# A change to a kernel

A Trainium2 kernel in Tile. Each change is traced through the code before it is run; then its result is given, and at the end why.

## The inputs

From the reference program:

~~~python
D_MODEL = 1024
BATCH = 1
SEQ = 512
DEPTH = 2
DEC_BATCH = 1
DEC_SEQ = 32
PAST_LEN = 512
CHUNK = 64
D_CONV = 1024
CONV_W = 3
N_HEADS = 16
QK_NOPE = 64
QK_ROPE = 32
V_HEAD = 64
Q_LORA = 384
KV_LORA = 256
D_FF = 2816
ROPE_THETA = 10000.0
EPS = 1e-6
Q_BLOCK = 128
ATTN_SCALE = (QK_NOPE + QK_ROPE) ** -0.5
NEG_INF = -1e30
D_IN = 3 * D_CONV + Q_LORA + KV_LORA + QK_ROPE + 2 * D_MODEL
kernel_name = "hybrid_shortconv_mla_stream_step"
_drawn_inputs = setup_inputs
def setup_inputs(seed: int = 0) -> dict:
    key = jax.random.key(seed)
    ks = jax.random.split(key, 24)
    f32 = jnp.float32
    def nrm(k, shape, scale):
        return jax.random.normal(k, shape, f32) * scale
    def gain(k, n):
        return 1.0 + 0.05 * jax.random.normal(k, (DEPTH, n), f32)
    return {
        "x_prompt": nrm(ks[0], (BATCH, SEQ, D_MODEL), 1.0),
        "x_sample": nrm(ks[1], (DEC_BATCH, DEC_SEQ, D_MODEL), 1.0),
        "state_conv": nrm(ks[2], (DEPTH, DEC_BATCH, CONV_W - 1, D_CONV), 1.0),
        "cache_ckv": nrm(ks[3], (DEPTH, DEC_BATCH, PAST_LEN, KV_LORA), 1.0),
        "cache_krope": nrm(ks[4], (DEPTH, DEC_BATCH, PAST_LEN, QK_ROPE), 1.0),
        "w_in": nrm(ks[5], (DEPTH, D_MODEL, D_IN), D_MODEL ** -0.5),
        "norm_attn_pre": gain(ks[6], D_MODEL),
        "norm_attn_post": gain(ks[7], D_MODEL),
        "norm_q": gain(ks[8], Q_LORA),
        "norm_kv": gain(ks[9], KV_LORA),
        "w_uq": nrm(ks[10], (DEPTH, Q_LORA, N_HEADS * (QK_NOPE + QK_ROPE)), Q_LORA ** -0.5),
        "w_ukv": nrm(ks[11], (DEPTH, KV_LORA, N_HEADS * (QK_NOPE + V_HEAD)), KV_LORA ** -0.5),
        "conv_w": nrm(ks[12], (DEPTH, CONV_W, D_CONV), CONV_W ** -0.5),
        "w_conv_out": nrm(ks[13], (DEPTH, D_CONV, D_MODEL), D_CONV ** -0.5),
        "w_attn_out": nrm(ks[14], (DEPTH, N_HEADS * V_HEAD, D_MODEL), (N_HEADS * V_HEAD) ** -0.5),
        "w_merge": nrm(ks[15], (DEPTH, D_MODEL, D_MODEL), D_MODEL ** -0.5),
        "norm_ffn_pre": gain(ks[16], D_MODEL),
        "norm_ffn_post": gain(ks[17], D_MODEL),
        "w_gate_up": nrm(ks[18], (DEPTH, D_MODEL, 2 * D_FF), D_MODEL ** -0.5),
        "w_down": nrm(ks[19], (DEPTH, D_FF, D_MODEL), D_FF ** -0.5),
    }
def setup_inputs(seed=0):
    import zlib
    import numpy as np
    out = dict(_drawn_inputs(seed))
    spreads = {}
    factors = {'norm_q': 7.212}
    for name, (base, spread) in spreads.items():
        noise = np.random.default_rng([zlib.crc32(name.encode()), seed]).standard_normal(out[name].shape)
        drawn = base * np.exp(spread * noise) if base else spread * noise
        out[name] = __import__('jax').numpy.asarray(drawn.astype(out[name].dtype))
    for name, factor in factors.items():
        out[name] = (out[name] * factor).astype(out[name].dtype)
    return out
~~~

## The kernel

This version passes the check below.

~~~python
from contextlib import ExitStack
import concourse.bass as bass
import concourse.tile as tile
from concourse import mybir
from concourse._compat import with_exitstack
F32 = mybir.dt.float32
F32R = mybir.dt.float32r
I32 = mybir.dt.int32
AF = mybir.ActivationFunctionType
ALU = mybir.AluOpType
AX = mybir.AxisListType
P = 128
NL = 2
T = 544
TH = 272
NP = 512
NS = 32
PB = NP - TH
NC = 8
FFC = 22
EPS = 1e-6
QSCALE2 = 96.0
GO = {"attn_pre": 0, "attn_post": 8, "ffn_pre": 16, "ffn_post": 24, "q": 32, "kv": 35, "conv": 37}
NG = 61
TB3 = (0, 128, 144)
SHUF = [(i + 16) % 32 for i in range(32)]
@with_exitstack
def kernel_body(
    ctx: ExitStack,
    tc: tile.TileContext,
    x0: bass.AP,
    hist: bass.AP,
    gains: bass.AP,
    rope: bass.AP,
    ident_d: bass.AP,
    mask_d: bass.AP,
    ckv_n: bass.AP,
    ckv_t: bass.AP,
    krope_t: bass.AP,
    w_in: bass.AP,
    w_a: bass.AP,
    w_b: bass.AP,
    w_mix: bass.AP,
    w_gu: bass.AP,
    w_dn: bass.AP,
    w_ukt: bass.AP,
    w_uv: bass.AP,
    y_out: bass.AP,
    conv_out: bass.AP,
    ckv_out: bass.AP,
    kr_out: bass.AP,
):
    nc = tc.nc
    pe, dve, act, pool = nc.tensor, nc.vector, nc.scalar, nc.gpsimd
    const = ctx.enter_context(tc.tile_pool(name="const", bufs=1))
    rawp = ctx.enter_context(tc.tile_pool(name="rawp", bufs=1))
    wp = ctx.enter_context(tc.tile_pool(name="wp", bufs=1))
    bp = ctx.enter_context(tc.tile_pool(name="bp", bufs=17))
    tp = ctx.enter_context(tc.tile_pool(name="tp", bufs=6))
    sp = ctx.enter_context(tc.tile_pool(name="sp", bufs=6))
    psp = ctx.enter_context(tc.tile_pool(name="psp", bufs=1, space=bass.MemoryType.PSUM))
    dramp = ctx.enter_context(tc.tile_pool(name="dramp", bufs=1, space=bass.MemoryType.DRAM))
    uid = [0]
    def nm(s):
        uid[0] += 1
        return f"{s}_{uid[0]}"
    def blk(shape, dt=F32, s="b"):
        return bp.tile(shape, dt, tag="b", name=nm(s))
    def tmp(shape, dt=F32, s="t"):
        return tp.tile(shape, dt, tag="t", name=nm(s))
    def small(shape, dt=F32, s="s"):
        return sp.tile(shape, dt, tag="s", name=nm(s))
    def tiny(shape, s="y"):
        return sp.tile(shape, F32, tag="y", name=nm(s), bufs=16)
    wide = [False]
    turn = [0]
    cnt = {}
    def ring(key, n):
        cnt[key] = cnt.get(key, -1) + 1
        return f"{key}{cnt[key] % n}"
    def bank(tag):
        t = ring(tag, {"d": 3, "s": 2, "t": 2, "v": 1}[tag])
        return psp.tile([P, 512], F32, tag=t, name=nm("ps_" + t))
    def psd(n=512):
        tag = "d"
        if wide[0]:
            tag = "dstdstd"[turn[0] % 7]
            turn[0] += 1
        return bank(tag)[:, :n]
    def f32(ap):
        return ap.bitcast(F32)
    ident = const.tile([P, P], F32, name="ident")
    ones = const.tile([P, P], F32, name="ones")
    cosT = const.tile([P, T], F32, name="cosT")
    sinT = const.tile([P, T], F32, name="sinT")
    gn = const.tile([P, NL, NG], F32, name="gn")
    histt = const.tile([P, NL, NC, 2], F32, name="histt")
    nc.gpsimd.dma_start(ident, ident_d)
    nc.gpsimd.dma_start(gn, gains)
    dve.memset(ones, 1.0)
    x_mid = [dramp.tile([2, P, NC, TH], F32, name=f"x_mid{l}") for l in range(NL)]
    x_end = dramp.tile([2, P, NC, TH], F32, name="x_end")
    def g(l, key, c):
        return gn[:, l, GO[key] + c : GO[key] + c + 1]
    def split(hi, lo, src, eng_hi=None):
        act.copy(hi, src)
        dve.tensor_sub(lo, src, f32(hi))
    def prep(src, width, big=False):
        raw = rawp.tile([P, 1024], F32, tag=ring("raw", 2), name=nm("raw"))
        nc.sync.dma_start(raw[:, :width], src)
        w = blk([P, 2, 1024], F32R, "w") if big else wp.tile([P, 2, 1024], F32R, tag=ring("w", 3), name=nm("w"))
        split(w[:, 0, :width], w[:, 1, :width], raw[:, :width])
        return w
    def mm3(ps, whi, wlo, xhi, xlo, first, last):
        pe.matmul(ps, lhsT=wlo, rhs=xhi, start=first, stop=False)
        pe.matmul(ps, lhsT=whi, rhs=xlo, start=False, stop=False)
        pe.matmul(ps, lhsT=whi, rhs=xhi, start=False, stop=last)
    def dense(ps, w, rhs, nk, off=0, k0=0, first=True, last=True):
        for k in range(nk):
            o = off + k * P
            mm3(ps, w[:, 0, o : o + P], w[:, 1, o : o + P], rhs[0][:, k0 + k, :], rhs[1][:, k0 + k, :],
                first and k == 0, last and k == nk - 1)
    class Acc:
        def __init__(self):
            self.t = None
            self.q = []
        def square(self, src):
            sq = small([P, TH], s="sq")
            act.activation(sq, src, AF.Square)
            self.q.append(sq)
        def merge(self):
            sq = self.q.pop(0)
            if self.t is None:
                self.t = sq
            else:
                n = small([P, TH], s="acc")
                dve.tensor_add(n, self.t, sq)
                self.t = n
        def add(self, src):
            self.square(src)
            self.merge()
    def rsqrt_cols(accs):
        n = 3 * len(accs)
        ps = psd(n)
        v = tiny([P, 12], "v")[:, :n]
        for i, (acc, scale, eps) in enumerate(accs):
            for b, o in enumerate(TB3):
                pe.matmul(ps[:, 3 * i + b : 3 * i + b + 1], lhsT=acc.t[:, o : o + P], rhs=ones[:, 0:1], start=True, stop=True)
        for i, (acc, scale, eps) in enumerate(accs):
            dve.tensor_scalar(v[:, 3 * i : 3 * i + 3], ps[:, 3 * i : 3 * i + 3], scale, eps, op0=ALU.mult, op1=ALU.add)
        y = tiny([P, 12], "y")[:, :n]
        t = tiny([P, 12], "t")[:, :n]
        dve.tensor_scalar(y.bitcast(I32), v.bitcast(I32), -0.5, float(0x5F3759DF), op0=ALU.mult, op1=ALU.add)
        for _ in range(3):
            dve.tensor_mul(t, y, y)
            dve.scalar_tensor_tensor(t, t, -0.5, v, op0=ALU.mult, op1=ALU.mult)
            dve.scalar_tensor_tensor(y, t, 1.5, y, op0=ALU.add, op1=ALU.mult)
        out = []
        for i in range(len(accs)):
            d = small([P, TH], s="dg")
            for b, (o, a) in enumerate(((0, 0), (P, 0), (2 * P, 112))):
                dve.tensor_scalar_mul(d[:, o : min(o + P, TH)], ident[:, a:P], y[:, 3 * i + b : 3 * i + b + 1])
            out.append(d)
        return out
    def bcast(d, tag="v"):
        ps = bank(tag)[:, :TH]
        for o in (0, P, 2 * P):
            e = min(o + P, TH)
            pe.matmul(ps[:, o:e], lhsT=ones, rhs=d[:, o:e], start=True, stop=True)
        return ps
    FS = 1.0 / (NC * P)
    def stages(n, *fs):
        for t in range(n + len(fs) - 1):
            for d, f in enumerate(fs):
                if 0 <= t - d < n:
                    f(t - d)
    def norm_split(l, key, src, r, dst):
        hi = blk([P, NC, TH], F32R, "hh")
        lo = blk([P, NC, TH], F32R, "hl")
        t = {}
        def scale(c):
            t[c] = small([P, TH], s="hf")
            dve.scalar_tensor_tensor(t[c], src[:, c, :], g(l, key, c), r, op0=ALU.mult, op1=ALU.mult)
            act.copy(hi[:, c, :], t[c])
        def low(c):
            dve.tensor_sub(lo[:, c, :], t[c], f32(hi[:, c, :]))
        stages(NC, scale, low)
        dst.append((hi, lo))
    def post_chain(l, post_key, pre_l, pre_key, m, acc, xb, x_dst, dst):
        d = rsqrt_cols([(acc, FS, EPS)])[0]
        yield
        yield
        r = bcast(d)
        acc2 = Acc()
        ys = {}
        def scale(c):
            ys[c] = small([P, TH], s="y_")
            dve.scalar_tensor_tensor(ys[c], m[:, c, :], g(l, post_key, c), r, op0=ALU.mult, op1=ALU.mult)
        def resid(c):
            dve.tensor_add(xb[:, c, :], ys[c], xb[:, c, :])
            if pre_key is None and c % 2:
                nc.sync.dma_start(x_dst[:, c - 1 : c + 1, :], xb[:, c - 1 : c + 1, :])
            if pre_key is not None:
                acc2.square(xb[:, c, :])
        stages(NC, scale, resid, *([lambda c: acc2.merge()] if pre_key is not None else []))
        if pre_key is None:
            return
        nc.gpsimd.dma_start(x_dst, xb)
        for _ in range(3):
            yield
        d = rsqrt_cols([(acc2, FS, EPS)])[0]
        yield
        yield
        r = bcast(d)
        norm_split(pre_l, pre_key, xb, r, dst)
    chains = []
    def step():
        for ch in list(chains):
            if next(ch, 0) == 0:
                chains.remove(ch)
    def drain():
        while chains:
            step()
    def rope_apply(xr):
        sh = tmp([P, T], s="sh")
        dve.stream_shuffle(sh, xr, SHUF)
        dve.tensor_mul(sh, sh, sinT)
        dve.tensor_mul(xr, xr, cosT)
        dve.tensor_add(xr, xr, sh)
    h = []
    wide[0] = True
    for hf in range(2):
        xb = blk([P, NC, TH], F32, "x0")
        acc = Acc()
        for q in range(4):
            (nc.sync, nc.scalar)[q % 2].dma_start(xb[:, 2 * q : 2 * q + 2, :], x0[hf][:, 2 * q : 2 * q + 2, :])
        for c in range(NC):
            acc.add(xb[:, c, :])
        d = rsqrt_cols([(acc, FS, EPS)])[0]
        norm_split(0, "attn_pre", xb, bcast(d), h)
    nc.gpsimd.dma_start(cosT, rope[0])
    nc.gpsimd.dma_start(sinT, rope[1])
    nc.gpsimd.dma_start(histt, hist)
    for l in range(NL):
        wide[0] = True
        def win_tiles(ms, run=1, big=False):
            ms = list(ms)
            for a in range(0, len(ms), run):
                ws = {}
                for hf in range(2):
                    for m in ms[a : a + run]:
                        if m not in ws:
                            ws[m] = prep(w_in[l, m], 1024, big)
                        if hf >= len(h):
                            drain()
                        ps = psd(TH)
                        dense(ps, ws[m], h[hf], NC)
                        yield m, hf, ps
        lat = [blk([P, 5, TH], F32, "lat") for _ in range(2)]
        kr = tmp([P, T], s="kr")
        accq = [Acc(), Acc()]
        acck = [Acc(), Acc()]
        for m, hf, ps in win_tiles(range(6), 6, True):
            if m < 5:
                act.copy(lat[hf][:, m, :], ps)
                (accq if m < 3 else acck)[hf].add(ps)
            else:
                act.copy(kr[:, hf * TH : (hf + 1) * TH], ps)
            step()
        wide[0] = False
        slot = [blk([P, 4, NP], F32R, f"slot{i}") for i in range(2)]
        mrow = (96, 32)
        for i in range(2):
            nc.gpsimd.dma_start(slot[i][mrow[i] : mrow[i] + 32, :, :], mask_d.bitcast(F32R))
        kra = blk([P, 2, 1056], F32R, "kra")
        krs = kra[:, :, 0:T]
        qbd = kra[:, :, T : T + NP].rearrange("p x (r c) -> p x r c", r=4)
        pool.memset(f32(qbd), 0.0)
        qsn = const.tile([P, 8, 64], F32, tag="qsn", name=nm("qsn"))
        pool.memset(qsn, 0.0)
        krc = tmp([P, NP], s="krc")
        nc.gpsimd.dma_start(krc, krope_t[l])
        z = [blk([P, NC, TH], F32, "z") for _ in range(2)]
        ncv = const.tile([P, NC, 4], F32, name=f"ncv{l}")
        def conv_units():
            for i in range(NC):
                ue = tmp([P, NP + NS + 4], s="ue")
                pool.memset(ue[:, 0:2], 0.0)
                pool.tensor_copy(ue[:, NP + 2 : NP + 4], histt[:, l, i, :])
                cs = {}
                for m, hf, ps in win_tiles([6 + 3 * i]):
                    cs[hf] = small([P, TH], s="cs")
                    act.copy(cs[hf], ps)
                    yield
                for m, hf, ps in win_tiles([7 + 3 * i]):
                    if hf == 0:
                        dve.tensor_mul(ue[:, 2 : 2 + TH], cs[0], ps)
                    else:
                        dve.tensor_mul(ue[:, 2 + TH : 2 + NP], cs[1][:, :PB], ps[:, :PB])
                        dve.tensor_mul(ue[:, NP + 4 :], cs[1][:, PB:], ps[:, PB:])
                        pool.tensor_copy(ncv[:, i, 0:2], ue[:, NP : NP + 2])
                        pool.tensor_copy(ncv[:, i, 2:4], ue[:, NP + 2 + NS : NP + 4 + NS])
                        L = NP + NS + 2
                        cv = tmp([P, L], s="cv")
                        act.mul(cv, ue[:, 0:L], g(l, "conv", 3 * i))
                        for j in (1, 2):
                            dve.scalar_tensor_tensor(cv, ue[:, j : j + L], g(l, "conv", 3 * i + j), cv, op0=ALU.mult, op1=ALU.add)
                    yield
                for m, hf, ps in win_tiles([8 + 3 * i]):
                    if hf == 0:
                        dve.tensor_mul(z[0][:, i, :], cv[:, :TH], ps)
                    else:
                        dve.tensor_mul(z[1][:, i, :PB], cv[:, TH:NP], ps[:, :PB])
                        dve.tensor_mul(z[1][:, i, PB:], cv[:, NP + 2 :], ps[:, PB:])
                    yield
        tg = [None, None]
        def gate_units():
            for hf in range(2):
                tg[hf] = blk([P, NC, TH], F32, "tg")
            for m in range(NC):
                wg = prep(w_in[l, 30 + m], 1024)
                for hf in range(2):
                    ps = psd(TH)
                    dense(ps, wg, h[hf], NC)
                    act.copy(tg[hf][:, m, :], ps)
                    yield
        def chain_units():
            yield from conv_units()
            yield from gate_units()
        du = chain_units()
        def fill(n=1):
            for _ in range(n):
                next(du, None)
        fill()
        dk0, dk1, dq0, dq1 = rsqrt_cols([(acck[0], 1.0 / 256, EPS), (acck[1], 1.0 / 256, EPS),
                                         (accq[0], QSCALE2 / 384, EPS * QSCALE2), (accq[1], QSCALE2 / 384, EPS * QSCALE2)])
        fill(2)
        qn = []
        cf = blk([P, 2, T], F32, "cf")
        c = blk([P, 2, 2, T], F32R, "c")
        for hf in range(2):
            r = bcast((dk0, dk1)[hf], "s")
            hs = slice(hf * TH, (hf + 1) * TH)
            for k in range(2):
                dve.scalar_tensor_tensor(cf[:, k, hs], lat[hf][:, 3 + k, :], g(l, "kv", k), r, op0=ALU.mult, op1=ALU.mult)
            split(c[:, 0, :, hs], c[:, 1, :, hs], cf[:, :, hs])
        for hf in range(2):
            r = bcast((dq0, dq1)[hf], "t")
            q_ = blk([P, 2, 3, TH], F32R, "qn")
            for k in range(3):
                t = small([P, TH], s="qf")
                dve.scalar_tensor_tensor(t, lat[hf][:, k, :], g(l, "q", k), r, op0=ALU.mult, op1=ALU.mult)
                split(q_[:, 0, k, :], q_[:, 1, k, :], t)
            qn.append((q_[:, 0], q_[:, 1]))
        nc.gpsimd.dma_start(ckv_out[l], cf)
        rope_apply(kr)
        nc.gpsimd.dma_start(kr_out[l], kr[0:32, :])
        for i in range(2):
            b0 = 64 if i == 0 else 0
            split(slot[i][b0 : b0 + 32, 2, :], slot[i][b0 : b0 + 32, 3, :], kr[b0 : b0 + 32, :NP])
        split(krs[:, 0, :NP], krs[:, 1, :NP], krc)
        split(krs[:, 0, NP:], krs[:, 1, NP:], kr[:, NP:])
        fill(2)
        cns = const.tile([NS, 2, 256], F32R, tag="cns", name=nm("cns"))
        pt = bank("t")
        for k in range(2):
            pe.transpose(pt[:NS, k * P : (k + 1) * P], cf[:, k, NP:T], ident)
        split(cns[:, 0], cns[:, 1], pt[:NS, :256])
        pth = blk([P, 4, 512], F32R, "pth")
        ptl = blk([P, 4, 512], F32R, "ptl")
        for t in (pth, ptl):
            for b in (0, 2):
                pool.memset(f32(t[:, b, 0:P]), 0.0)
        rh, rl = pth[:, 3, :], ptl[:, 3, :]
        at = [blk([P, NC, TH], F32, "at") for _ in range(2)]
        TB = {(0, 1): (0, 0), (0, 0): (0, 256), (1, 0): (1, 0), (1, 1): (1, 256), (1, 2): (2, 256), (1, 3): (2, 0)}
        vs = {}
        def attn_group(r):
            wa = prep(w_a[l, r, :, 0:384], 384)
            xr = tmp([P, T], s="xr")
            for hf in range(2):
                ps = psd(TH)
                dense(ps, wa, qn[hf], 3)
                act.copy(xr[:, hf * TH : (hf + 1) * TH], ps)
            rope_apply(xr)
            split(rh, rl, xr[:, :NP])
            for i in range(4):
                s = slice(32 * i, 32 * i + 32)
                split(qbd[s, 0, r, s], qbd[s, 1, r, s], xr[s, NP:])
        def attn_v(r):
            wa = prep(w_a[l, r, :, 384:896], 512)
            v = blk([P, 2, 4, 256], F32R, "v")
            for t2 in range(2):
                ps = psd(512)
                for t in range(2):
                    tt = 2 * t2 + t
                    for k in range(2):
                        o = k * 256
                        mm3(ps[:, t * 256 : t * 256 + 256], c[:, 0, k, tt * P : tt * P + P], c[:, 1, k, tt * P : tt * P + P],
                            wa[:, 0, o : o + 256], wa[:, 1, o : o + 256], k == 0, k == 1)
                pr = ps.rearrange("p (t n) -> p t n", t=2)
                split(v[:, 0, 2 * t2 : 2 * t2 + 2, :], v[:, 1, 2 * t2 : 2 * t2 + 2, :], pr)
            vs[r] = v
        def attn_prep(j):
            wb = prep(w_b[l, j], 640)
            ps = psd(512)
            for k in range(2):
                o = 384 + k * P
                mm3(ps, wb[:, 0, o : o + P], wb[:, 1, o : o + P], c[:, 0, k, :NP], c[:, 1, k, :NP], k == 0, k == 1)
            for i in range(2):
                s = slice(64 * i, 64 * i + 64)
                split(slot[i][s, 2, :], slot[i][s, 3, :], ps[s, :])
                hq = 32 * ((2 * j + i) % 4)
                b0 = 64 if i == 0 else 0
                nc.gpsimd.dma_start(slot[i][b0 : b0 + 32, 0, :], rh[hq : hq + 32, :])
                nc.gpsimd.dma_start(slot[i][b0 : b0 + 32, 1, :], rl[hq : hq + 32, :])
            for hf in range(2):
                ps = psd(TH)
                dense(ps, wb, qn[hf], 3)
                n = TH if hf == 0 else PB
                for i in range(2):
                    s = slice(64 * i, 64 * i + 64)
                    split(slot[i][s, 0, hf * TH : hf * TH + n], slot[i][s, 1, hf * TH : hf * TH + n], ps[s, :n])
                    if hf == 1:
                        act.copy(qsn[s, j, 32 * i : 32 * i + 32], ps[s, PB:])
        probs = {}
        last_exp = [None]
        def attn_s(k, qt):
            sl = slot[k % 2]
            n = (256, 256, 384, 512)[qt]
            nk = (qt + 1) * P
            ps = bank("s")
            q = slice(qt * P, qt * P + P)
            mm3(ps[:, :n], sl[:, 0, q], sl[:, 1, q], sl[:, 2, :n], sl[:, 3, :n], True, True)
            mx = tiny([P, 1])
            dve.tensor_reduce(mx, ps[:, :nk], axis=AX.X, op=ALU.max, negate=True)
            pr = tmp([P, NP], s="pr")
            sm = tiny([P, 1])
            act.activation(pr[:, :nk], ps[:, :nk], AF.Exp, bias=mx, accum_out=sm)
            rs = tiny([P, 1])
            dve.reciprocal(rs, sm)
            dve.tensor_scalar_mul(pr[:, :nk], pr[:, :nk], rs)
            probs[qt] = pr
        TP = (((1, 1, 1), (2, 0, 0), (3, 1, 0)),
              ((0, 2, 0), (1, 3, 0), (2, 2, 1), (3, 3, 1)),
              ((1, 3, 3), (2, 2, 2), (3, 3, 2)))
        def attn_t(b):
            pt = bank("t")
            for o, qt, kt in TP[b]:
                pe.transpose(pt[:, o * P : o * P + P], probs[qt][:, kt * P : kt * P + P], ident)
            o = 0 if b == 1 else P
            split(pth[:, b, o:], ptl[:, b, o:], pt[:, o:])
        def attn_pv(k):
            j, i = k // 2, k % 2
            v = vs[j // 2]
            pv = bank("v")
            jj = (j % 2) * P
            for qp in range(2):
                nkt = 2 + 2 * qp
                for kt in range(nkt):
                    b, o = TB[(qp, kt)]
                    mm3(pv[:, qp * 256 : qp * 256 + 256], v[:, 0, kt, jj : jj + P], v[:, 1, kt, jj : jj + P],
                        pth[:, b, o : o + 256], ptl[:, b, o : o + 256], kt == 0, kt == nkt - 1)
            s = slice(64 * i, 64 * i + 64)
            act.copy(at[0][s, j, :], pv[s, :TH])
            act.copy(at[1][s, j, :PB], pv[s, TH:])
        attn_group(0)
        fill()
        attn_v(0)
        attn_prep(0)
        fill(2)
        for k in range(16):
            attn_s(k, 0)
            attn_s(k, 1)
            fill()
            attn_s(k, 2)
            attn_s(k, 3)
            attn_t(0)
            if k % 4 == 2 and k < 14:
                attn_group(k // 4 + 1)
            fill()
            attn_t(1)
            attn_t(2)
            if k % 2 == 1 and k < 15:
                attn_prep(k // 2 + 1)
            fill()
            attn_pv(k)
            if k % 4 == 3 and k < 15:
                attn_v(k // 4 + 1)
        nc.gpsimd.dma_start(conv_out[l], ncv)
        ct = blk([P, 2, 2, T], F32R, "ct")
        cn = blk([P, 2, 4, 256], F32R, "cn")
        for src, dst in ((ckv_t, ct[:, :, :, :NP]), (ckv_n, cn)):
            raw = rawp.tile([P, 1024], F32, tag=ring("raw", 2), name=nm("raw"))
            nc.sync.dma_start(raw, src[l])
            rr = raw.rearrange("p (a b) -> p a b", a=2 if src is ckv_t else 4)
            split(dst[:, 0], dst[:, 1], rr)
        act.copy(ct[:, :, :, NP:], f32(c[:, :, :, NP:]))
        qcs, prs, ptss = {}, {}, {}
        def smp_q(hh):
            uk = rawp.tile([P, 4, 256], F32, tag=ring("raw", 2), name=nm("uk"))
            nc.sync.dma_start(uk, w_ukt[l, hh])
            qc = blk([P, 2, 2, 256], F32R, "qc")
            for m in range(2):
                ps = psd(256)
                for j in range(4):
                    pe.matmul(ps[:, j * 64 : j * 64 + 64], lhsT=uk[:, j, m * P : m * P + P],
                              rhs=qsn[:, 4 * hh + j, :], start=True, stop=True)
                split(qc[:, 0, m, :], qc[:, 1, m, :], ps)
            qcs[hh] = qc
        def smp_s(hh, gi):
            qc = qcs[hh]
            gg = slice(gi * P, gi * P + P)
            pr = tmp([P, T], s="prs")
            mxs, pss, sms = [], [], []
            for n0 in (0, TH):
                ps = bank("s")[:, :TH]
                ns = slice(n0, n0 + TH)
                for k in range(2):
                    mm3(ps, qc[:, 0, k, gg], qc[:, 1, k, gg], ct[:, 0, k, ns], ct[:, 1, k, ns], k == 0, False)
                mm3(ps, qbd[:, 0, 2 * hh + gi], qbd[:, 1, 2 * hh + gi], krs[:, 0, ns], krs[:, 1, ns], False, True)
                mx = tiny([P, 1])
                dve.tensor_reduce(mx, ps, axis=AX.X, op=ALU.max, negate=True)
                mxs.append(mx)
                pss.append(ps)
            mx = tiny([P, 1])
            dve.tensor_tensor(mx, mxs[0], mxs[1], op=ALU.min)
            for i, n0 in enumerate((0, TH)):
                sm = tiny([P, 1])
                last_exp[0] = act.activation(pr[:, n0 : n0 + TH], pss[i], AF.Exp, bias=mx, accum_out=sm)
                sms.append(sm)
            sm = tiny([P, 1])
            dve.tensor_add(sm, sms[0], sms[1])
            rs = tiny([P, 1])
            dve.reciprocal(rs, sm)
            dve.tensor_scalar_mul(pr, pr, rs)
            prs[gi] = pr
        def smp_t(hh, gi):
            gg = slice(gi * P, gi * P + P)
            if gi == 0:
                ptss[hh] = (blk([P, 2, 4, 256], F32R, "pts"), tmp([NS, 2, 256], F32R, s="pte"))
            pts, pte = ptss[hh]
            pr = prs[gi]
            pt = bank("t")
            for kt in range(4):
                pe.transpose(pt[:, kt * P : kt * P + P], pr[:, kt * P : kt * P + P], ident)
            p4 = pt.rearrange("p (k n) -> p k n", k=4)
            split(pts[:, 0, :, gg], pts[:, 1, :, gg], p4)
            pt = bank("t")
            pe.transpose(pt[:NS, :P], pr[:, NP:], ident)
            split(pte[:, 0, gg], pte[:, 1, gg], pt[:NS, :P])
        cxs = {}
        def smp_c(hh):
            pts, pte = ptss[hh]
            cx = tmp([P, 2, 256], s="cx")
            for m in range(2):
                ps = psd(256)
                mo = slice(m * P, m * P + P)
                for kt in range(4):
                    mm3(ps, cn[:, 0, kt, mo], cn[:, 1, kt, mo], pts[:, 0, kt, :], pts[:, 1, kt, :], kt == 0, False)
                mm3(ps, cns[:, 0, mo], cns[:, 1, mo], pte[:, 0, :], pte[:, 1, :], False, True)
                act.copy(cx[:, m, :], ps)
            cxs[hh] = cx
        def smp_v(hh):
            uv = rawp.tile([P, 2, 512], F32, tag=ring("raw", 2), name=nm("uv"))
            nc.sync.dma_start(uv, w_uv[l, hh])
            ps = psd(256)
            for j in range(4):
                for m in range(2):
                    pe.matmul(ps[:, j * 64 : j * 64 + 64], lhsT=uv[:, m, j * P : j * P + P],
                              rhs=cxs[hh][:, m, j * 64 : j * 64 + 64], start=m == 0, stop=m == 1)
            p4 = ps.rearrange("p (j i q) -> p j i q", j=4, i=2)
            for i in range(2):
                s = slice(64 * i, 64 * i + 64)
                act.copy(at[1][s, 4 * hh : 4 * hh + 4, PB:], p4[s, :, i, :])
        def expand(src, dst):
            for hf in range(2):
                hi = blk([P, NC, TH], F32R, "xh")
                lo = blk([P, NC, TH], F32R, "xl")
                for q in range(4):
                    s = slice(2 * q, 2 * q + 2)
                    split(hi[:, s, :], lo[:, s, :], src[hf][:, s, :])
                dst.append((hi, lo))
        zz, aa = [], []
        smp_q(0)
        fill()
        smp_s(0, 0)
        smp_q(1)
        fill()
        smp_s(0, 1)
        fill()
        smp_t(0, 0)
        smp_s(1, 0)
        fill()
        smp_t(0, 1)
        smp_s(1, 1)
        fill()
        smp_c(0)
        smp_t(1, 0)
        fill()
        smp_t(1, 1)
        smp_v(0)
        fill()
        smp_c(1)
        fill()
        smp_v(1)
        expand(z, zz)
        fill(100)
        expand(at, aa)
        wide[0] = True
        for hf in range(2):
            for q in range(4):
                s = slice(2 * q, 2 * q + 2)
                act.activation(tg[hf][:, s, :], tg[hf][:, s, :], AF.Sigmoid)
        for m in range(NC):
            wo = prep(w_mix[l, m], 1024)
            for hf in range(2):
                ps = psd(TH)
                dense(ps, wo, zz[hf], NC)
                dve.tensor_mul(tg[hf][:, m, :], tg[hf][:, m, :], ps)
        mxb = [(blk([P, NC, TH], F32R, "mh"), blk([P, NC, TH], F32R, "ml")) for _ in range(2)]
        for m in range(NC):
            wg = prep(w_in[l, 38 + m], 1024)
            sg = [None, None]
            for hf in range(2):
                ps = psd(TH)
                dense(ps, wg, h[hf], NC)
                sg[hf] = small([P, TH], s="sg")
                act.activation(sg[hf], ps, AF.Sigmoid)
            wo = prep(w_mix[l, 8 + m], 1024)
            for hf in range(2):
                ps = psd(TH)
                dense(ps, wo, aa[hf], NC)
                dve.tensor_mul(sg[hf], sg[hf], ps)
                dve.tensor_add(sg[hf], sg[hf], tg[hf][:, m, :])
                split(mxb[hf][0][:, m, :], mxb[hf][1][:, m, :], sg[hf])
        def tail(units, nk_pieces, big, rhs, l, post_key, pre_l, pre_key, x_src, x_dst):
            out = []
            mres = [blk([P, NC, TH], F32, "m") for _ in range(2)]
            accs = [Acc(), Acc()]
            ws = {}
            for m, hf in units:
                if m not in ws:
                    ws[m] = [prep(src(m), w, (m, i) in big) for i, (src, w) in enumerate(nk_pieces)]
                ps = psd(TH)
                for pi, (src, wdt) in enumerate(nk_pieces):
                    dense(ps, ws[m][pi], rhs(hf, pi), wdt // P, first=pi == 0, last=pi == len(nk_pieces) - 1)
                    step()
                act.copy(mres[hf][:, m, :], ps)
                accs[hf].add(ps)
                if m == NC - 1:
                    xb = blk([P, NC, TH], F32, "xb")
                    nc.gpsimd.dma_start(xb, x_src(hf))
                    chains.append(post_chain(l, post_key, pre_l, pre_key, mres[hf], accs[hf], xb, x_dst(hf), out))
            return out
        xs = x0 if l == 0 else x_end
        units = [(m, hf) for hf in range(2) for m in range(8)]
        h2 = tail(units, [(lambda m: w_mix[l, 16 + m], 1024)], {(m, 0) for m in range(8)}, lambda hf, pi: mxb[hf], l,
                  "attn_post", l, "ffn_pre", lambda hf: xs[hf], lambda hf: x_mid[l][hf])
        ff = [[(blk([P, n, TH], F32R, "fh"), blk([P, n, TH], F32R, "fl")) for n in (8, 8, 6)] for _ in range(2)]
        wg = {}
        GR = 4
        def gu(i, hf):
            for u in range(2):
                if (i, u) not in wg:
                    wg[(i, u)] = prep(w_gu[l, 2 * i + u], 1024, 3 <= 2 * i + u < 2 * GR)
            if hf >= len(h2):
                drain()
            ps = psd(TH)
            dense(ps, wg[(i, 0)], h2[hf], NC)
            sl = small([P, TH], s="sl")
            act.activation(sl, ps, AF.Silu)
            step()
            ps = psd(TH)
            dense(ps, wg[(i, 1)], h2[hf], NC)
            dve.tensor_mul(sl, sl, ps)
            fh, fl = ff[hf][i // 8]
            split(fh[:, i % 8, :], fl[:, i % 8, :], sl)
            step()
        for i, hf in [(i, hf) for hf in range(2) for i in range(GR)] + [(i, hf) for i in range(GR, FFC) for hf in range(2)]:
            gu(i, hf)
        pieces = [(lambda m: w_dn[l, m, :, 0:1024], 1024), (lambda m: w_dn[l, m, :, 1024:2048], 1024),
                  (lambda m: w_dn[l, m, :, 2048:2816], 768)]
        units = [(m, hf) for m in range(6) for hf in range(2)] + [(6, 0), (7, 0), (6, 1), (7, 1)]
        last = l == NL - 1
        h = tail(units, pieces, {(6, i) for i in range(3)}, lambda hf, pi: ff[hf][pi], l, "ffn_post", l + 1,
                 None if last else "attn_pre", lambda hf: x_mid[l][hf], lambda hf: y_out[hf] if last else x_end[hf])
        if last:
            drain()
def _layout(inputs):
    import numpy as np
    d = {k: np.asarray(v) for k, v in inputs.items()}
    def tiles(w, mt):
        k, n = w.shape
        return np.ascontiguousarray(w.reshape(k // P, P, n // mt, mt).transpose(2, 1, 0, 3)).reshape(n // mt, P, -1)
    def halves(x):
        return np.ascontiguousarray(x.reshape(2, TH, NC, P).transpose(0, 3, 2, 1))
    a = {}
    a["x0"] = halves(np.concatenate([d["x_prompt"][0], d["x_sample"][0]], axis=0))
    a["hist"] = np.ascontiguousarray(d["state_conv"][:, 0].reshape(NL, 2, NC, P).transpose(3, 0, 2, 1))
    gl = []
    for k in ("norm_attn_pre", "norm_attn_post", "norm_ffn_pre", "norm_ffn_post", "norm_q", "norm_kv"):
        gl.append(d[k].reshape(NL, -1, P).transpose(2, 0, 1))
    gl.append(d["conv_w"].reshape(NL, 3, NC, P).transpose(3, 0, 2, 1).reshape(P, NL, 24))
    a["gains"] = np.ascontiguousarray(np.concatenate(gl, axis=2))
    pos = np.arange(T, dtype=np.float32)
    inv = np.power(np.float32(10000.0), -np.arange(16, dtype=np.float32) / np.float32(16))
    ang = (inv[:, None] * pos[None, :]).astype(np.float32)
    cos, sin = np.cos(ang), np.sin(ang)
    a["rope"] = np.stack([np.tile(np.concatenate([cos, cos]), (4, 1)), np.tile(np.concatenate([-sin, sin]), (4, 1))]).astype(np.float32)
    a["ident"] = np.eye(P, dtype=np.float32)
    mask = np.zeros((32, 4, NP), np.float32)
    ch = np.arange(NP) // 64
    for kc in range(8):
        mask[kc, 0] = np.where(ch < kc, -(2.0**100), 0.0)
        mask[kc, 2] = ch == kc
    a["mask"] = mask
    ck = d["cache_ckv"][:, 0]
    a["ckv_n"] = np.ascontiguousarray(ck.reshape(NL, 4, P, 256).transpose(0, 2, 1, 3)).reshape(NL, P, 1024)
    a["ckv_t"] = np.ascontiguousarray(ck.reshape(NL, NP, 2, P).transpose(0, 3, 2, 1)).reshape(NL, P, 1024)
    a["krope_t"] = np.ascontiguousarray(np.tile(d["cache_krope"][:, 0].transpose(0, 2, 1), (1, 4, 1)))
    win, wa, wb, wmix, wgu, wdn, wukt, wuv = ([] for _ in range(8))
    for l in range(NL):
        w = d["w_in"][l]
        cols = [w[:, 3072:3712], np.tile(w[:, 3712:3744], (1, 4))]
        for i in range(NC):
            cols += [w[:, o + i * P : o + i * P + P] for o in (1024, 2048, 0)]
        cols += [w[:, 3744:4768], w[:, 4768:5792]]
        win.append(tiles(np.concatenate(cols, axis=1), P))
        uq = d["w_uq"][l].reshape(384, 16, 96)
        ukv = d["w_ukv"][l].reshape(256, 16, 128)
        qr = tiles(uq[:, :, 64:].reshape(384, 512), P)
        qnp = tiles(uq[:, :, :64].reshape(384, 1024), P)
        kn = np.ascontiguousarray(ukv[:, :, :64])
        vv = np.ascontiguousarray(ukv[:, :, 64:]).reshape(256, 1024)
        wa.append(np.concatenate([qr, tiles(vv, 256)], axis=2))
        wb.append(np.concatenate([qnp, tiles(kn.reshape(256, 1024), P)], axis=2))
        wmix.append(np.concatenate([tiles(d[k][l], P) for k in ("w_conv_out", "w_attn_out", "w_merge")], axis=0))
        gu = tiles(d["w_gate_up"][l], P)
        wgu.append(np.stack([gu[:FFC], gu[FFC:]], axis=1).reshape(2 * FFC, P, 1024))
        wdn.append(tiles(d["w_down"][l], P))
        wukt.append(kn.reshape(256, 2, 4, P).transpose(1, 3, 2, 0).reshape(2, P, 4, 256))
        wuv.append(vv.reshape(2, P, 2, 512).transpose(2, 1, 0, 3))
    for k, v in (("w_in", win), ("w_a", wa), ("w_b", wb), ("w_mix", wmix), ("w_gu", wgu), ("w_dn", wdn), ("w_ukt", wukt), ("w_uv", wuv)):
        a[k] = np.ascontiguousarray(np.stack(v))
    return a
_OUTS = [("y_out", (2, P, NC, TH)), ("conv_out", (NL, P, NC, 4)), ("ckv_out", (NL, P, 2, T)), ("kr_out", (NL, 32, T))]
def kernel(**inputs):
    import numpy as np
    import concourse.bacc as bacc
    from concourse.bass_utils import run_bass_kernel_spmd
    nc = bacc.Bacc("TRN2", target_bir_lowering=False, num_devices=1)
    a = _layout(inputs)
    arrays, args = {}, []
    for name, v in a.items():
        arrays[f"in_{name}"] = v
        args.append(nc.dram_tensor(f"in_{name}", v.shape, F32, kind="ExternalInput").ap())
    for name, shape in _OUTS:
        args.append(nc.dram_tensor(f"out_{name}", shape, F32, kind="ExternalOutput").ap())
    with tile.TileContext(nc) as tc:
        kernel_body(tc, *args)
    r = run_bass_kernel_spmd(nc, [arrays], core_ids=[0]).results[0]
    y = r["out_y_out"].transpose(0, 3, 2, 1).reshape(T, NC * P)
    cv = r["out_conv_out"].transpose(0, 3, 2, 1).reshape(NL, 4, NC * P)
    ck = r["out_ckv_out"].transpose(0, 3, 2, 1).reshape(NL, T, 256)
    kr = r["out_kr_out"].transpose(0, 2, 1)
    def o(v):
        return np.ascontiguousarray(v)
    return (o(y[None, :NP]), o(y[None, NP:]), o(cv[:, None, :2]), o(ck[:, None, :NP]), o(kr[:, None, :NP]),
            o(cv[:, None, 2:]), o(ck[:, None, NP:]), o(kr[:, None, NP:]))
~~~

## The check

Each version is built for the chip and then run in the instruction-level simulator with its race detector on. The run must end, and the outputs must be finite and agree with the reference within bounds. A version can fail by a data race, a semaphore race, a deadlock, NaN or inf, wrong values, a read of memory that it has not written, or a refusal by the build. The simulator fills memory that was never written with NaN and refuses most reads of bytes that still belong to an earlier tile. Tile gives a tile its slot at its first write; tiles of one tag take their slots in the order in which the code first writes them, while other ready work may be reordered; a deadlock over slots is found when the kernel is built.

## Change 1, to the kernel above

~~~diff
--- before.py
+++ after.py
@@ -174,45 +174,84 @@
             for d, f in enumerate(fs):
                 if 0 <= t - d < n:
                     f(t - d)
+    NW = NC // 2
+    def pair(t, c):
+        return t[:, 2 * c : 2 * c + 2, :]
+    def wide_r(r):
+        return r.unsqueeze(1).to_broadcast([P, 2, TH])
+    class Acc2:
+        def __init__(self):
+            self.q = []
+            self.w = None
+            self.t = None
+        def square(self, src):
+            sq = tmp([P, 2, TH], s="sqw")
+            act.activation(sq, src, AF.Square)
+            self.q.append(sq)
+        def merge(self):
+            sq = self.q.pop(0)
+            if self.w is None:
+                self.w = sq
+            else:
+                dve.tensor_add(self.w, self.w, sq)
+        def fold(self):
+            self.t = small([P, TH], s="acc")
+            dve.tensor_add(self.t, self.w[:, 0, :], self.w[:, 1, :])
     def norm_split(l, key, src, r, dst):
         hi = blk([P, NC, TH], F32R, "hh")
         lo = blk([P, NC, TH], F32R, "hl")
         t = {}
         def scale(c):
-            t[c] = small([P, TH], s="hf")
-            dve.scalar_tensor_tensor(t[c], src[:, c, :], g(l, key, c), r, op0=ALU.mult, op1=ALU.mult)
-            act.copy(hi[:, c, :], t[c])
+            t[c] = tmp([P, 2, TH], s="hf")
+            dve.tensor_mul(t[c], pair(src, c), wide_r(r))
+            for e in range(2):
+                act.mul(hi[:, 2 * c + e, :], t[c][:, e, :], g(l, key, 2 * c + e))
         def low(c):
-            dve.tensor_sub(lo[:, c, :], t[c], f32(hi[:, c, :]))
-        stages(NC, scale, low)
+            for e in range(2):
+                cc = 2 * c + e
+                dve.scalar_tensor_tensor(lo[:, cc, :], t[c][:, e, :], g(l, key, cc), f32(hi[:, cc, :]),
+                                         op0=ALU.mult, op1=ALU.subtract)
+        stages(NW, scale, low)
         dst.append((hi, lo))
-    def post_chain(l, post_key, pre_l, pre_key, m, acc, xb, x_dst, dst):
+    def post_chain(pre_l, pre_key, m, acc, xb, x_dst, dst):
         d = rsqrt_cols([(acc, FS, EPS)])[0]
         yield
         yield
         r = bcast(d)
-        acc2 = Acc()
-        ys = {}
+        acc2 = Acc2()
         def scale(c):
-            ys[c] = small([P, TH], s="y_")
-            dve.scalar_tensor_tensor(ys[c], m[:, c, :], g(l, post_key, c), r, op0=ALU.mult, op1=ALU.mult)
+            dve.tensor_mul(pair(m, c), pair(m, c), wide_r(r))
         def resid(c):
-            dve.tensor_add(xb[:, c, :], ys[c], xb[:, c, :])
-            if pre_key is None and c % 2:
-                nc.sync.dma_start(x_dst[:, c - 1 : c + 1, :], xb[:, c - 1 : c + 1, :])
-            if pre_key is not None:
-                acc2.square(xb[:, c, :])
-        stages(NC, scale, resid, *([lambda c: acc2.merge()] if pre_key is not None else []))
+            dve.tensor_add(pair(xb, c), pair(m, c), pair(xb, c))
+            if pre_key is None:
+                nc.sync.dma_start(pair(x_dst, c), pair(xb, c))
+            else:
+                acc2.square(pair(xb, c))
+        stages(NW, scale, resid, *([lambda c: acc2.merge()] if pre_key is not None else []))
         if pre_key is None:
             return
+        acc2.fold()
         nc.gpsimd.dma_start(x_dst, xb)
         for _ in range(3):
             yield
         d = rsqrt_cols([(acc2, FS, EPS)])[0]
         yield
         yield
-        r = bcast(d)
-        norm_split(pre_l, pre_key, xb, r, dst)
+        norm_split(pre_l, pre_key, xb, bcast(d), dst)
+    def first_chain(xb, src, dst, delay):
+        acc = Acc2()
+        for q in range(NW):
+            (nc.sync, nc.scalar)[q % 2].dma_start(pair(xb, q), pair(src, q))
+        for q in range(NW):
+            acc.square(pair(xb, q))
+            acc.merge()
+        acc.fold()
+        for _ in range(delay):
+            yield
+        d = rsqrt_cols([(acc, FS, EPS)])[0]
+        for _ in range(delay):
+            yield
+        norm_split(0, "attn_pre", xb, bcast(d), dst)
     chains = []
     def step():
         for ch in list(chains):
@@ -230,14 +269,8 @@
     h = []
     wide[0] = True
     for hf in range(2):
-        xb = blk([P, NC, TH], F32, "x0")
-        acc = Acc()
-        for q in range(4):
-            (nc.sync, nc.scalar)[q % 2].dma_start(xb[:, 2 * q : 2 * q + 2, :], x0[hf][:, 2 * q : 2 * q + 2, :])
-        for c in range(NC):
-            acc.add(xb[:, c, :])
-        d = rsqrt_cols([(acc, FS, EPS)])[0]
-        norm_split(0, "attn_pre", xb, bcast(d), h)
+        chains.append(first_chain(blk([P, NC, TH], F32, "x0"), x0[hf], h, 2 * hf))
+        step()
     nc.gpsimd.dma_start(cosT, rope[0])
     nc.gpsimd.dma_start(sinT, rope[1])
     nc.gpsimd.dma_start(histt, hist)
@@ -256,12 +289,25 @@
                         ps = psd(TH)
                         dense(ps, ws[m], h[hf], NC)
                         yield m, hf, ps
+        def gate_u(ue, cs, hf, ps):
+            if hf == 0:
+                dve.tensor_mul(ue[:, 2 : 2 + TH], cs[0], ps)
+            else:
+                dve.tensor_mul(ue[:, 2 + TH : 2 + NP], cs[1][:, :PB], ps[:, :PB])
+                dve.tensor_mul(ue[:, NP + 4 :], cs[1][:, PB:], ps[:, PB:])
         lat = [blk([P, 5, TH], F32, "lat") for _ in range(2)]
         kr = tmp([P, T], s="kr")
         accq = [Acc(), Acc()]
         acck = [Acc(), Acc()]
-        for m, hf, ps in win_tiles(range(6), 6, True):
-            if m < 5:
+        first = [{}, {}]
+        ue0 = tmp([P, NP + NS + 4], s="ue")
+        for m, hf, ps in win_tiles(range(8), 8, True):
+            if m == 6:
+                first[0][hf] = small([P, TH], s="cs")
+                act.copy(first[0][hf], ps)
+            elif m == 7:
+                gate_u(ue0, first[0], hf, ps)
+            elif m < 5:
                 act.copy(lat[hf][:, m, :], ps)
                 (accq if m < 3 else acck)[hf].add(ps)
             else:
@@ -284,27 +330,27 @@
         ncv = const.tile([P, NC, 4], F32, name=f"ncv{l}")
         def conv_units():
             for i in range(NC):
-                ue = tmp([P, NP + NS + 4], s="ue")
+                ue = ue0 if i == 0 else tmp([P, NP + NS + 4], s="ue")
                 pool.memset(ue[:, 0:2], 0.0)
                 pool.tensor_copy(ue[:, NP + 2 : NP + 4], histt[:, l, i, :])
-                cs = {}
-                for m, hf, ps in win_tiles([6 + 3 * i]):
-                    cs[hf] = small([P, TH], s="cs")
-                    act.copy(cs[hf], ps)
-                    yield
-                for m, hf, ps in win_tiles([7 + 3 * i]):
-                    if hf == 0:
-                        dve.tensor_mul(ue[:, 2 : 2 + TH], cs[0], ps)
-                    else:
-                        dve.tensor_mul(ue[:, 2 + TH : 2 + NP], cs[1][:, :PB], ps[:, :PB])
-                        dve.tensor_mul(ue[:, NP + 4 :], cs[1][:, PB:], ps[:, PB:])
-                        pool.tensor_copy(ncv[:, i, 0:2], ue[:, NP : NP + 2])
-                        pool.tensor_copy(ncv[:, i, 2:4], ue[:, NP + 2 + NS : NP + 4 + NS])
-                        L = NP + NS + 2
-                        cv = tmp([P, L], s="cv")
-                        act.mul(cv, ue[:, 0:L], g(l, "conv", 3 * i))
-                        for j in (1, 2):
-                            dve.scalar_tensor_tensor(cv, ue[:, j : j + L], g(l, "conv", 3 * i + j), cv, op0=ALU.mult, op1=ALU.add)
+                if i > 0:
+                    cs = {}
+                    for m, hf, ps in win_tiles([6 + 3 * i]):
+                        cs[hf] = small([P, TH], s="cs")
+                        act.copy(cs[hf], ps)
+                        yield
+                    for m, hf, ps in win_tiles([7 + 3 * i]):
+                        gate_u(ue, cs, hf, ps)
+                        if hf == 0:
+                            yield
+                pool.tensor_copy(ncv[:, i, 0:2], ue[:, NP : NP + 2])
+                pool.tensor_copy(ncv[:, i, 2:4], ue[:, NP + 2 + NS : NP + 4 + NS])
+                L = NP + NS + 2
+                cv = tmp([P, L], s="cv")
+                act.mul(cv, ue[:, 0:L], g(l, "conv", 3 * i))
+                for j in (1, 2):
+                    dve.scalar_tensor_tensor(cv, ue[:, j : j + L], g(l, "conv", 3 * i + j), cv, op0=ALU.mult, op1=ALU.add)
+                if i > 0:
                     yield
                 for m, hf, ps in win_tiles([8 + 3 * i]):
                     if hf == 0:
@@ -483,7 +529,8 @@
             attn_t(2)
             if k % 2 == 1 and k < 15:
                 attn_prep(k // 2 + 1)
-            fill()
+            else:
+                fill()
             attn_pv(k)
             if k % 4 == 3 and k < 15:
                 attn_v(k // 4 + 1)
@@ -639,19 +686,23 @@
             mres = [blk([P, NC, TH], F32, "m") for _ in range(2)]
             accs = [Acc(), Acc()]
             ws = {}
+            left = [NC, NC]
             for m, hf in units:
+                left[hf] -= 1
                 if m not in ws:
                     ws[m] = [prep(src(m), w, (m, i) in big) for i, (src, w) in enumerate(nk_pieces)]
                 ps = psd(TH)
                 for pi, (src, wdt) in enumerate(nk_pieces):
                     dense(ps, ws[m][pi], rhs(hf, pi), wdt // P, first=pi == 0, last=pi == len(nk_pieces) - 1)
                     step()
-                act.copy(mres[hf][:, m, :], ps)
+                if (m, hf) == (5, 0) and len(nk_pieces) > 1:
+                    del ws[m]
+                act.mul(mres[hf][:, m, :], ps, g(l, post_key, m))
                 accs[hf].add(ps)
-                if m == NC - 1:
+                if left[hf] == 0:
                     xb = blk([P, NC, TH], F32, "xb")
                     nc.gpsimd.dma_start(xb, x_src(hf))
-                    chains.append(post_chain(l, post_key, pre_l, pre_key, mres[hf], accs[hf], xb, x_dst(hf), out))
+                    chains.append(post_chain(pre_l, pre_key, mres[hf], accs[hf], xb, x_dst(hf), out))
             return out
         xs = x0 if l == 0 else x_end
         units = [(m, hf) for hf in range(2) for m in range(8)]
@@ -681,7 +732,7 @@
             gu(i, hf)
         pieces = [(lambda m: w_dn[l, m, :, 0:1024], 1024), (lambda m: w_dn[l, m, :, 1024:2048], 1024),
                   (lambda m: w_dn[l, m, :, 2048:2816], 768)]
-        units = [(m, hf) for m in range(6) for hf in range(2)] + [(6, 0), (7, 0), (6, 1), (7, 1)]
+        units = [(m, hf) for m in range(5) for hf in range(2)] + [(5, 0), (6, 0), (7, 0), (6, 1), (7, 1), (5, 1)]
         last = l == NL - 1
         h = tail(units, pieces, {(6, i) for i in range(3)}, lambda hf, pi: ff[hf][pi], l, "ffn_post", l + 1,
                  None if last else "attn_pre", lambda hf: x_mid[l][hf], lambda hf: y_out[hf] if last else x_end[hf])
~~~

### Trace

1. Hunks in order.
   - Helpers: `pair`, `wide_r` (a step-0 view of PSUM bank `v0`) and `Acc2` (tag "t" squares, a tag "s" fold). `norm_split` and `post_chain` work on channel pairs, and `first_chain` is new.
   - Prologue: the two halves become chains with delays 0 and 2.
   - First projection: 8 big weights instead of 6. `ue0` (tag "t") and `first[0]` (tag "s") carry conv unit 0.
   - `conv_units`: unit 0 skips two projections and has 2 yields instead of 6.
   - Attention loop: the third `fill()` is dropped when k is odd and below 15.
   - `tail`: adds `left`, applies the post gain at PSUM evacuation, and has `del ws[5]`. The FFN unit order now ends (5,0),(6,0),(7,0),(6,1),(7,1),(5,1).

2. Sizes. `[P,2,TH]` is 2176 B and the "t" slot is already 548*4 = 2192 B. Tag "b" stays at 8704 B. No pool grows.

3. Operand legality. `dve.tensor_mul(t[c], pair(src, c), wide_r(r))` has one PSUM input and one SBUF input. The Trainium skill's PSUM page allows at most one tensor input from PSUM. The view covers 272 fp32 read twice, inside one bank. `act.mul` with a `[P,1]` gain is the ACTIVATE scale pointer. `lo` is `(t*g) - hi` with op0 mult and op1 subtract, the right sign and operand order. Whether `unsqueeze(1).to_broadcast` exists on this view rests on the builder; its meaning and shape are consistent.

4. Does moving the gain change the norm? `act.mul(mres..., ps, g(post))` stores the gained value, while `accs[hf].add(ps)` squares the raw `ps`. The RMS is therefore of the ungained value, as before. `post_chain` multiplies by r and adds xb: `m*g*r + x`. Correct. `Acc2` sums pairs 0..3 into `w`; `fold` adds its two halves, giving all 8 channels. `fold` precedes both `rsqrt_cols` calls that read `acc.t`.

5. Prologue chains. Half 0 has delay 0, so one `next` runs to its end and `h` has length 1. Half 1 yields once in the prologue. Steps after m=0,1,2,3 then give yield 2, `rsqrt_cols` with yield 3, yield 4, and `norm_split`. So `h[1]` exists before hf=1, and `if hf >= len(h): drain()` is a further guard. The append order is 0, 1.

6. `ue0` contents. At m=7, hf=0 writes columns 2:274; hf=1 writes 274:514 and 516:548. `conv_units` at i=0 writes 0:2 by memset and 514:516 from `histt`. All 548 columns are written before `act.mul(cv, ue[:, 0:L], ...)`. m=6 stores `first[0][hf]` before m=7 of the same hf reads it, for both halves. Weight indices 6 and 7 match `6 + 3*i` and `7 + 3*i` at i=0; index 8 remains in `win_tiles([8])`. The `ncv` copies follow both gate writes.

7. Tag "b" in the first projection, 17 slots. Layer 0: h 4, xb of half 1, weights 8, lat 2 = 15 at most. Layer 1: h[0] 2, mres[1] and xb[1] 2, weights 8, lat[0] 1 = 13, then hh/hl of half 1 = 15, lat[1] 16 even if nothing were freed. The six `ff[1]` blocks leave by already issued matmuls that need none of these. No cycle.

8. z is now first written at fills 1 and 2, earlier than before. Held then: h 4, lat 2, slot 2, kra 1, z 2 = 11; cf and c make 13; qn 15; pth and ptl 17. lat and cf are freed by multiplies, splits, transposes and DMAs that need no new block. at 2 and v 1 then fit: 4+2+1+2+1+2+2+2+1 = 17. This is full, so tg needs care.

9. When does tg need a slot? Conv yields are 2 + 7*6 = 44, so fill 45 starts `gate_units`. Fills before the loop are 1+2+2+1+2 = 8. Each even/odd pair of k gives 3+2 = 5, so k=0..13 ends at 43. k=14 performs 44, 45, 46. The last reader of `qn` is `attn_prep(7)` at k=13, before fill 45. Two blocks are free or being freed by earlier matmuls, and tg takes them. The suspicion of a cycle through the "d" banks closes: no `attn_prep` follows fill 45.

10. Do all units finish? After k=15 the count is 49, and the eight sample fills make 57. Units total 60. Conv ended at 44, before `conv_out` and before `expand(z, zz)`. The last three gate units run in `fill(100)`, before the sigmoid reads `tg`.

11. Tag "t", 6 slots.
    - Layer start: kr and ue0 hold 2 while `norm_split` of half 1 cycles four `hf` tiles. Their readers need no slot but those of `hi` and `lo`, so they release.
    - After the projection: kr, ue0, krc, cv = 4; later kr, krc, ue1, sh = 4.
    - Attention: four `pr` and one conv tile = 5, with ue and cv together 6.
    - At k%4==2 and k < 14, `attn_group` asks for xr and sh, and these may have to wait. The transposes in `attn_t(0)`, `attn_t(1)` and `attn_t(2)` release `pr`, use only "t" PSUM banks and need neither sh nor xr. A cv requested afterwards waits on the same releases. No cycle at any phase of the shifted fills.

12. Tag "s", 6 slots. The busiest point is still hf=1, m=3 or 4: three accumulators, then t, sq, n = 6, as each merge releases two. m=6,7 at hf=1 hold four plus cs = 5. In layer 1, hf=0, the chain's folded `acc` or its `dg` adds one to at most 4. With four `dg` live, only cs0 joins (5).

13. FFN tail order. (5,0) loads rings w0..w2, then `del ws[m]`. (6,0) uses three "b" blocks. (7,0) loads the ring, (6,1) reads the big blocks, (7,1) reads the ring still holding m=7, and (5,1) loads it anew. No stale weight. Blocks at (6,0): ff 12, mres 2, weights 3 = 17. xb[0] is requested after (7,0), when the six `ff[0]` blocks have had their last read. `left[0]` reaches 0 at (7,0), `left[1]` at (5,1). In the attention tail both reach 0 at m=7, as before.

14. Chain timing in that tail. The half-0 chain takes 8 `next` calls; (6,1),(7,1),(5,1) give 9 steps. So `h[0]` is ready at return and the half-1 chain spans the next layer's m=0..7. In the last layer `drain()` runs the half-1 chain out, and each pair DMA to `y_out` follows its own `tensor_add`.

15. Weighing. The riskiest access is the first write of tg into a full tag "b"; it closes on `attn_prep(k // 2 + 1)` at k=13 preceding fill 45. Next is `wide_r(r)`, legal as the single PSUM input. The pair arithmetic, the moved gain and the reloaded m=5 weights all resolve. No fault was found; the residue is the broadcast view in the builder and the tight slot counts. The forecast is a pass.

Verdict before the run: it passes the check (chance of passing: 86 in 100).

### Result

The version passed the check.

## Why change 1 passed

A near version deadlocked:

~~~text
DeadlockException: Deadlock detected!
Tile qsn_1495_11986 (needed by I-11987, InstMemset from kernel.py::326) is waiting for a slot of tag 'qsn' of pool 'const' (bufs=1); all of that tag's slots are held by qsn_94_734.
Tile tg_621_3968 (needed by I-4000, InstTensorCopy from kernel.py::371) is waiting for a slot of tag 'b' of pool 'bp' (bufs=17); all of that tag's slots are held by at_140_1025, at_141_1026, c_117_889, hh_13_134, hh_53_347, hl_14_135, hl_54_348, kra_93_732, pth_138_1019, ptl_139_1020, qn_121_910, qn_126_927, slot0_91_728, slot1_92_729, v_608_3913, z_96_738, z_97_739.
[cut]
~~~

From that version to this one:

~~~diff
--- before.py
+++ after.py
@@ -530,5 +530,6 @@
             if k % 2 == 1 and k < 15:
                 attn_prep(k // 2 + 1)
-            fill()
+            else:
+                fill()
             attn_pv(k)
             if k % 4 == 3 and k < 15:
~~~

The tightest point is the first write of `tg` in `gate_units`. With 17 slots in tag `b`, nothing is free until `attn_prep(7)`, at k=13, has read `qn` for the last time. Conv units now end after 2 + 7·6 = 44 yields, so fill 45 opens the gates. Eight fills precede the loop. With the `else:`, k=0..13 adds 35, so fill 45 falls at k=14.

The near version ran three fills in every k. It had made 8 + 36 = 44 before k=12, so fill 45 came there, with five fills (45 to 49) ahead of `attn_prep(7)`. Its message lists 17 holders, among them `qn_121_910` and `qn_126_927`, with `tg_621_3968` waiting. The likely cycle: the gate copies wait for a slot while holding the three "d" banks, and `attn_prep(7)` needs those banks to release `qn`. The `qsn` memset waits further behind.

The original kernel had 48 conv yields, so only fill 49 preceded `attn_prep(7)`. It held one bank, leaving two for the `kn` product and the half-0 product. That frees `qn[0]`'s slot for `tg[0]`.

The deciding rule is slots at first write, in code order within a tag, as the check's text states; the counts come from the code.

On a chip. No chip run of this version is shown, and a pass in the simulator leaves that open.

The trace in hindsight. The forecast was right. Step 9 decided it: 44 conv yields, 43 fills after k=13, fill 45 at k=14, after the last read of `qn`. The near run confirms that this place is the real limit.

Step 12 is false in "m=3 or 4: three accumulators, then t, sq, n = 6". At m=3 `acck[1].t` is still `None`, so only four are held; six occurs at m=4.

Step 3 rested on a guess about the builder's broadcast view, and the pass settles that it builds. It also settles that the slots of steps 7, 8, 11 and 13 suffice, though not each count.

To carry over. When a change alters how many yields a filler generator makes, recount at which fill it first writes a tile of a full tag. Compare that point, and the PSUM banks taken before it, with the last read of the tiles that must free the slot.
